# A change to a kernel

A Trainium2 kernel in raw Bass. Each change is traced through the code before it is run; then its result is given, and at the end why.

## The inputs

From the reference program:

~~~python
D_MODEL = 1024
BATCH = 1
SEQ = 512
DEPTH = 1
CHUNK = 64
N_META = 16
PAD = CHUNK - N_META
A_KDIM = 128
A_HEADS = D_MODEL // A_KDIM
A_FDIM = A_HEADS * A_KDIM
A_WIDTH = D_MODEL // 2
A_VDIM = A_WIDTH // A_HEADS
POOL_WINDOWS = (2, 4, 8, 16)
B_GROUPS = 4
B_WIDTH = D_MODEL // 2
B_GDIM = B_WIDTH // B_GROUPS
N_BRANCH = 2
SPLITS = (A_FDIM, 2 * A_FDIM, 2 * A_FDIM + A_WIDTH, 2 * A_FDIM + 2 * A_WIDTH,
          2 * A_FDIM + 2 * A_WIDTH + B_WIDTH, 2 * A_FDIM + 2 * A_WIDTH + B_WIDTH + D_MODEL)
IN_COLS = 2 * A_FDIM + 2 * A_WIDTH + B_WIDTH + N_BRANCH * D_MODEL
D_FF = ((8 * D_MODEL // 3 + 127) // 128) * 128
CONV_W = 3
EPS = 1e-6
DEPTH_2 = 2
HEAD_DIM = 64
N_Q_HEADS = 12
N_KV_HEADS_A = 4
N_MEM_HEADS = 4
N_MEM = 256
MIX_WIDTH = (N_Q_HEADS + N_MEM_HEADS) * HEAD_DIM
W_IN_A = (N_Q_HEADS + 2 * N_KV_HEADS_A + N_MEM_HEADS) * HEAD_DIM
W_IN_B = (3 * N_Q_HEADS + N_MEM_HEADS) * HEAD_DIM
WINDOW = 128
BLOCK = 128
GRID_W = 64
NA_ROWS_MAX = 8
NA_COLS = 16
def setup_inputs(seed=0):
    out = dict(first_inputs(seed))
    for name, value in second_inputs(seed + 1).items():
        if name != "x":
            out[name + "_2"] = value
    return out
def setup_inputs(seed=0):
    import zlib
    import numpy as np
    out = dict(_drawn_inputs(seed))
    spreads = {}
    factors = {'b_f': 8.0,
     'head_norm_g': 2.733,
     'conv_b': 8.0,
     'norm_mix_2': 6.479,
     'norm_ffn_2': 2.726,
     'norm_mem_2': 8.0,
     'norm_final_2': 2.875,
     'sink_a_2': 4.831}
    for name, (base, spread) in spreads.items():
        noise = np.random.default_rng([zlib.crc32(name.encode()), seed]).standard_normal(out[name].shape)
        drawn = base * np.exp(spread * noise) if base else spread * noise
        out[name] = __import__('jax').numpy.asarray(drawn.astype(out[name].dtype))
    for name, factor in factors.items():
        out[name] = (out[name] * factor).astype(out[name].dtype)
    return out
~~~

## The kernel

This version passes the check below. Parts that the changes do not touch are left out, as marked.

~~~python
from contextlib import ExitStack
import concourse.bass as bass
from concourse import mybir
from concourse.alu_op_type import AluOpType as ALU
ACT = mybir.ActivationFunctionType
AX = mybir.AxisListType
F32 = mybir.dt.float32
F32R = mybir.dt.float32r
U8 = mybir.dt.uint8
P = 128
D = 1024
KD = D // P
SEQ = 512
META = 16
T1 = META + SEQ
# ... lines 16 to 26 left out
FH = FT // 2
HD = 64
QH = 12
KVA = 4
MH = 4
AH = QH + MH
NMEM = 256
GRID_R, GRID_C = 8, 64
BC = GRID_C // 4
NEG = -1e30
SLOT = FH * P
UNIT = KD * P
def columns():
    at, n = {}, 0
    for name, width in (("lb0", 8), ("lb1", 8), ("norm1", 8), ("b_f", 8), ("head_g", 4), ("pool_scale", 4),
                        ("norm2", 8), ("conv_w", 3 * FT), ("conv_b", FT), ("final_g", 8), ("mix_g", 16),
                        ("ffn_g", 16), ("mem_g", 8), ("out_g", 8), ("sink", QH)):
        at[name] = n
# ... lines 45 to 48 left out
    at, n = {}, 0
    for name, width in (("ident", P), ("ones", P), ("pair_ones", P), ("restart", T1), ("first_counts", 64),
                        ("eps", 1), ("slopes", QH)):
        at[name] = n
# ... lines 53 to 55 left out
def build(nc, t):
    pc, cc = columns(), constant_columns()
    ctx = ExitStack()
    with ctx:
        def sem(name):
            return ctx.enter_context(nc.semaphore(name))
        fixed = [(nc.sbuf_usable_end - nc.sbuf_bytes_remaining + 31) // 32 * 32]
        def sb(at, name, shape, dt=F32):
            size = 1 if dt == U8 else 4
            for n in shape[1:]:
                size *= n
            x = nc.alloc_sbuf_tensor_at(name, shape, dt, offset=at[0])
            at[0] += (size + 31) // 32 * 32
            return x
        par = sb(fixed, "par", [P, pc["all"]])
        con = sb(fixed, "con", [P, cc["all"]])
        masks = sb(fixed, "masks", [P, LEVELS, P], U8)
        lbc = sb(fixed, "lbc", [P, 5, KD])
        stat = sb(fixed, "stat", [P, 13, 6])
# ... lines 75 to 80 stand in the diff
        w_lo = [sb(fixed, f"w_lo{i}", [P, SLOT], F32R) for i in range(2)]
        H = sb(fixed, "H", [P, KD, T1])
        z_hi = sb(fixed, "z_hi", [P, KD, T1], F32R)
        z_lo = sb(fixed, "z_lo", [P, KD, T1], F32R)
        region = fixed[0]
        at = [region]
# ... lines 87 to 93 left out
        scratch = at[0]
        at = [first_rows]
# ... lines 96 to 101 left out
        at = [scratch]
# ... lines 103 to 110 left out
        at = [scratch + 5 * 4 * T1]
# ... lines 112 to 114 left out
        at = [region + 2 * HEADS * 4 * T1]
        mix_hi = sb(at, "mix_hi", [P, KD, T1], F32R)
        mix_lo = sb(at, "mix_lo", [P, KD, T1], F32R)
        at = [region]
# ... lines 119 to 128 left out
        mz_hi = sb(at, "mz_hi", [P, KD, NMEM], F32R)
        mz_lo = sb(at, "mz_lo", [P, KD, NMEM], F32R)
        ur, vr = cv[0], cv[1]
        memory_end = at[0]
# ... lines 133 to 138 stand in the diff
        row_max = [sb(at, f"row_max{i}", [P, 4]) for i in range(3)]
        neg_max = [sb(at, f"neg_max{i}", [P, 4]) for i in range(3)]
        row_sum = [sb(at, f"row_sum{i}", [P, 4]) for i in range(3)]
        sink_exp = [sb(at, f"sink_exp{i}", [P, 4]) for i in range(3)]
        rsum = [sb(at, f"rsum{i}", [P, 4]) for i in range(3)]
        rpb_last = sb(at, "rpb_raw2", [P, GRID_R, 48])
        at = [region]
        q_pair = sb(at, "q_pair", [P, QH, SEQ], F32R)
        q_mem = sb(at, "q_mem", [P, MH, SEQ])
        y_heads = sb([region], "y_heads", [P, AH, SEQ])
        k_hi = sb(at, "k_hi", [P, QH, SEQ], F32R)
        k_lo = sb(at, "k_lo", [P, QH, SEQ], F32R)
        v_tok = sb(at, "v_tok", [P, 4, QH * HD])
# ... lines 152 to 163 stand in the diff
                          for kind, slots in (("hi", (1, 3, 6, 11)), ("lo", (2, 5, 7, 15))))
        at = [scratch]
        lf = sb(at, "lf", [P, T1])
        kk = sb(at, "kk", [P, T1])
        A = sb(at, "A", [P, T1])
        qe = sb(at, "qe", [P, SEQ])
        kd = sb(at, "kd", [P, META + 3 * P])
        X = [sb(at, f"X{i}", [P, T1]) for i in range(3)]
# ... lines 172 to 181 left out
        B = sb(at, "B", [P, T1])
# ... lines 183 to 187 left out
        ident = con[:, cc["ident"]:cc["ident"] + P]
# ... lines 189 to 192 left out
        def vec(name, i=0):
            return par[:, bass.ds(pc[name] + i, 1)]
# ... lines 195 to 209 left out
        used = sem("used")
# ... lines 211 to 214 left out
        def stage(prefix, *names):
            return {n: sem(f"{prefix}_{n}") for n in names}
# ... lines 217 to 224 left out
        class Round:
# ... lines 226 to 229 left out
            def at(self, name, count):
                return self.sems[name], count + self.base[name]
# ... lines 232 to 263 left out
        for half in "ab":
# ... lines 265 to 271 left out
        UNITS, WIDTHS = {}, []
        for name, count, width in STREAM:
# ... lines 274 to 293 left out
        def blocked(x):
            return x.rearrange("p (b r c) -> p b r c", r=GRID_R, b=4)
        def banks(i):
            return (ps[1][:, 1, :], ps[2][:, 0, :], ps[2][:, 1, :])[i % 3]
        def z_bank(k):
            i, b = ((1, 0), (1, 1), (2, 0), (2, 1), (3, 0), (3, 1), (1, 0), (1, 1))[k]
            return ps[i][:, b, :]
        def x_bank(c):
            return ps[(0, 2, 3, 2)[c]]
        def first_scale(column, rows=P):
# ... lines 304 to 309 stand in the diff
            return (ps[0][:, 0, :], ps[0][:, 1, :], ps[1][:, 0, :])[r][:, 0:4 * HD]
        def v_bank(l, half, c):
            if l == 0 or half:
                return ps[(0, 3)[c // 2]][:, c % 2, :]
# ... lines 314 to 318 left out
        def last_bank(m, half=0):
# ... lines 320 to 322 left out
            return (ur, vr)[m % 2]
        def last_scale(c):
            return stat[:, 5, c:c + 1]
        def span(memory, b):
# ... lines 327 to 334 stand in the diff
        CONV = SEQ + 4
        def conv_outs(s):
            if s == 0:
# ... lines 338 to 354 left out
        block = ctx.enter_context(nc.Block())
        def cols(w, c0, kt=KD, k0=0, width=P):
            return w[k0 * P:(k0 + kt) * P, bass.ds(c0, width)].rearrange("(k p) c -> p k c", p=P)
# ... lines 358 to 360 left out
        def _(sp):
            sp.dma_start(con[:, 0:P], t["constants"][:, 0:P]).then_inc(ident_loaded, 16)
            sp.dma_start(meta_rows[:, :], t["meta_tokens"]).then_inc(meta_loaded, 16)
            for c in range(CHUNKS):
                sp.dma_start(x_rows[:, c, :], t["x"][0, c * P:(c + 1) * P, :]).then_inc(x_loaded[c], 16)
            sp.dma_start(par[:, :], t["parameters"]).then_inc(par_loaded, 16)
            def load(n, s, src, kt=KD, width=P):
                sp.wait_ge(lo_done, n + 1)
                sp.dma_start(raw[s][:, 0:kt * width].rearrange("p (k c) -> p k c", k=kt), src)\
                  .then_inc(w_loaded[s], 16)
# ... lines 371 to 374 left out
            sp.dma_start(con[:, P:], t["constants"][:, P:]).then_inc(const_loaded, 16)
# ... lines 376 to 378 left out
            sp.dma_start(mask_rows[:, :], t["level_masks"]).then_inc(late_loaded, 16)
            sp.dma_start(pool_w[:, :, :], t["w_pool"][0].rearrange("g c d -> c g d")).then_inc(late_loaded, 16)
# ... lines 381 to 397 left out
            def ffn(tag, w_up, w_down):
                for b, half in enumerate("ab"):
                    if tag == "" and b == 1:
                        sp.wait_ge(used, UNITS["up_a"] + 2)
                        sp.dma_start(mem_rows[:, :, :], t["mem_2"][0].rearrange("(c p) d -> p c d", p=P))\
                          .then_inc(mem_loaded, 16)
                        sp.dma_start(att_con[:, :], t["attention_constants"]).then_inc(att_loaded, 16)
# ... lines 405 to 420 left out
            def bias_load(h, r):
                sp.wait_ge(*atts[1].at("bias", h - 2))
                for rq in range(GRID_R):
                    rows = slice(GRID_R - 1 - rq, 2 * GRID_R - 1 - rq)
                    sp.dma_start(rpb_raw[r][rq * BC:(rq + 1) * BC, :, :],
                                 t["rpb"][bass.ds(h, 1), :, rows, :].rearrange("o c r x -> (o c) r x"))\
                      .then_inc(rpb_loaded[r], 16)
            for l in range(2):
                w = (t["w_in_a_2"], t["w_in_b_2"])[l][0]
# ... lines 430 to 444 stand in the diff
                for i in range((2, 8)[l]):
                    load(n + i, i % 2, cols(w, qkw + width * (i * kt // KD), kt, i * kt % KD, width), kt, width)
                w_out, n = t["w_out_2"][l], UNITS[f"out{l}"]
                load(n, 0, cols(w_out, 0))
                load(n + 1, 1, cols(w_out, P))
                if l == 1:
                    with sp.Fori(0, QH // 3 - 1) as g:
                        for r in range(3):
                            bias_load(3 * g + (3 + r), r)
# ... lines 454 to 457 left out
            for c in range(CHUNKS):
                sp.wait_ge(last[("out_dve", "out_pool")[c % 2]], c // 2 + 1)
                sp.wait_ge(last["out_act"], c + 1)
                sp.dma_start(t["out"][0, c * P:(c + 1) * P, :], out_rows[:, c, :]).then_inc(out_sent, 16)
            sp.wait_ge(out_sent, 16 * CHUNKS)
        @block.gpsimd
        def _(pool):
            for s, count in ((lo_done, 2), (used, 2), (ps_free[0], 1), (ps_free[1], 1), (mx["scan"], 1),
                             (mx["turn"], 1), (mx["score_read"], 2), (mx["o"], 1), (mx["o_read"], 1),
                             (brs["mixed"], 2), (brs["lo"], 2), (f1["lo"], 1)):
                pool.nop().then_inc(s, count)
            for name, count in ATT_START.items():
                pool.nop().then_inc(atts[0][name], count)
# ... lines 471 to 477 left out
            pool.memset(pin[:, :, 0:PADC], 0.0).then_inc(pools["step"], 1)
            pool.wait_ge(masks_ready, 1)
            pool.memset(pool_a[:, :], 0.0).then_inc(pools["step"], 1)
            pool.memset(pool_b[:, :], 0.0).then_inc(pools["step"], 1)
            steps = 3
            for g, w in enumerate(WINDOWS):
                pool.wait_ge(ps_free[g % 2], FREED["pinog"][g % 2] + 2 + g // 2)
                src, lag = pin[:, g, :], 1
                for r in range(g + 1):
                    dst = (pool_a, pool_b)[r % 2]
                    pool.wait_ge(pools["step"], steps)
                    pool.tensor_tensor(dst[:, lag:], src[:, lag:], src[:, 0:PADC + T1 - lag], ALU.add)\
                        .then_inc(pools["step"], 1)
                    steps += 1
                    src, lag = dst[:, :], 2 * lag
                pool.wait_ge(pools["step"], steps)
                c0 = cc["first_counts"] + 16 * g
                pool.tensor_tensor(src[:, PADC:PADC + 16], src[:, PADC:PADC + 16], con[:, c0:c0 + 16], ALU.mult)\
                    .then_inc(pools["step"], 1)
                pool.tensor_scalar(src[:, PADC + 16:], src[:, PADC + 16:], 1.0 / w, 1.0, ALU.mult, ALU.mult)\
                    .then_inc(pools["step"], 1)
                steps += 2
                pool.wait_ge(pools["step"], steps)
# ... lines 501 to 521 left out
            def ffn_low(s, tokens):
                for b in range(2):
# ... lines 524 to 526 left out
                    with pool.Fori(0, FH) as j:
                        body(j)
            ffn_low(f1, SEQ)
            for l in range(2):
                s = atts[l]
                pool.wait_ge(used, UNITS[("mem", "qk1")[l]] + 2)
                pool.memset(q_mem[HD:, :, :], 0.0).then_inc(s["zero"], 1)
                pool.wait_ge(*s.at("zero", 1))
                pool.wait_ge(att_loaded, 16)
# ... lines 536 to 544 stand in the diff
                        pool.wait_ge(rpb_loaded[r], 128 * g + 128)
                        pool.wait_ge(*s.at("ls", 4 * h - 8))
                        at_ = 0
                        for v, (first, n) in enumerate(((1, 2), (0, 3), (0, 2))):
# ... lines 549 to 563 stand in the diff
            for half in range(2):
                c = 2 * half + 1
                pool.wait_ge(last["inv"], 6 * half + 6)
                pool.tensor_scalar(out_rows[:, c, 0:DONE], out_rows[:, c, 0:DONE], last_scale(c), 1.0,
                                   ALU.mult, ALU.mult).then_inc(last["out_pool"], 1)
        @block.scalar
        def _(act):
            def split_hi(n, s, width=UNIT):
                act.wait_ge(w_loaded[s], (n - s) * 8 + 16)
                act.wait_ge(used, n + 1)
                act.activation(w_hi[s][:, 0:width], raw[s][:, 0:width], ACT.Copy).then_inc(hi_done, 1)
# ... lines 575 to 621 left out
            def qf_step(h):
                split_hi(n + 2 * h + 2, 0)
                act.wait_ge(used, n + 2 * h + 3)
                act.activation(two(sig[:, :]), out528(0), ACT.Sigmoid).then_inc(qs["sig"], 1)
                split_hi(n + 2 * h + 3, 1)
                act.wait_ge(used, n + 2 * h + 4)
# ... lines 628 to 631 left out
            def logarithms(h):
                act.wait_ge(mx["scan"], h + 1)
                act.activation(lf[:, :], qf[:, 2 * h + 1, :], ACT.Ln, scale=lbc[:, 1, h:h + 1],
                               bias=lbc[:, 0, h:h + 1]).then_inc(mx["ln"], 1)
            def log_keys(h):
                act.wait_ge(mx["sub"], LEVELS * h)
                act.wait_ge(mx["k"], h + 1)
                act.activation(B[:, :], kk[:, :], ACT.Ln, bias=tiny[:, :]).then_inc(mx["log_k"], 1)
# ... lines 640 to 642 left out
            act.activation(lbc[:, 2:4, :], lbc[:, 0:2, :], ACT.Exp).then_inc(lb_step, 1)
# ... lines 644 to 650 left out
            act.wait_ge(used, n + 6)
# ... lines 652 to 655 left out
            with act.Fori(0, 2) as i:
                for s in range(2):
                    split_hi(n + 2 * i + s + 2, s)
                    act.wait_ge(used, n + 2 * i + s + 3)
                    act.activation(two(pin[:, 2 * i + s, PADC:]), out528(s), ACT.Copy).then_inc(ps_free[s], 1)
            def expo(h, l):
# ... lines 662 to 664 left out
                act.activation(x[:, lo:], x[:, lo:], ACT.Exp).then_inc(mx["exp"], 1)
            def first_decays(h):
# ... lines 667 to 669 left out
                act.activation(kd[:, :], kd[:, :], ACT.Exp).then_inc(mx["kd_exp"], 1)
                expo(h, 2)
            for j in range(4):
# ... lines 673 to 676 left out
                act.wait_ge(used, n + j + 7)
# ... lines 678 to 683 left out
            def head(h):
# ... lines 685 to 689 left out
                act.activation(qe[:, :], A[:, META:], ACT.Exp).then_inc(mx["qe_exp"], 1)
                act.activation(dec[:, 0:3], A[:, META + P - 1:META + 3 * P:P], ACT.Exp).then_inc(mx["qe_exp"], 1)
                if h and h % 2 == 0:
                    squared(h // 2 - 1)
                act.wait_ge(used, n + 2 * h + 3)
# ... lines 695 to 801 left out
            def last_squares():
# ... lines 803 to 824 left out
                for half in range(2):
                    lo = half * HALF_SEQ
                    act.wait_ge(last["add"], half + 1)
# ... lines 828 to 876 left out
            def memory_keys(l, t_):
                act.wait_ge(used, n + 4 * l + t_ + 3)
# ... lines 879 to 900 left out
            def layer(l):
                n, freed = UNITS[f"qk{l}"], FREED[f"qk{l}"]
                queries, keys, s = 6, (2, 6)[l], atts[l]
                def rounded_heads(m):
                    act.wait_ge(*s.at("scaled", m + 1))
# ... lines 906 to 910 left out
                for m in range(queries + keys + 2):
# ... lines 912 to 919 left out
                    act.wait_ge(used, n + m + 3)
                    if 2 <= m < queries + keys:
                        act.wait_ge(*s.at("q_lo", m - 1))
                    for j in range(2):
                        heads = ps[half][j * HD:(j + 1) * HD, 0:1, :]
                        if m < queries:
                            x = act.activation(scaled_heads[half][0:HD, j:j + 1, :], heads, ACT.Copy, scale=HD ** -0.5)
                        elif m < queries + keys:
                            for rows in (slice(0, HD), slice(HD, P)):
                                x = act.activation(scaled_heads[half][rows, j:j + 1, :], heads, ACT.Copy)
                        else:
                            head = 2 * (m - queries - keys) + j
# ... lines 932 to 953 stand in the diff
                    _, width = span(memory, b)
                    act.wait_ge(*s.at("t", 4 * h + (b + 1)))
                    act.wait_ge(*s.at("y", 4 * h + (b - 1)))
                    act.activation(pts[b % 2][:, 0:width], ps[3][:, b % 2, 0:width], ACT.Copy).then_inc(s["pa"], 1)
                def step(h, r, n_, g):
                    mid, back = 1 <= n_ <= AH, 2 <= n_ < AH + 2
                    memory = n_ - 1 >= QH
                    if back:
                        copy(h - 2, n_ - 2 >= QH, 0)
                    if mid:
                        act.wait_ge(*s.at("neg", h))
                        if l == 0 and not memory:
                            act.activation(sink_exp[(r + 2) % 3][:, :], neg_max[(r + 2) % 3][:, :], ACT.Exp,
                                           bias=vec("sink", h - 1))
                        exps(h - 1, (r + 2) % 3, memory, (0,))
                    for b in (1, 2):
                        if back:
# ... lines 971 to 977 stand in the diff
                residual_squares(f"out{l}", SEQ, norm_f[l], lambda k: vec("ffn_g", KD * l + k))
                if l == 0:
                    ffn("0", SEQ, ffn2[0], norm_a1, norm_f0, g=lambda k: vec("mix_g", KD + k), order=1)
# ... lines 981 to 984 left out
        @block.vector
        def _(dve):
            def split_lo(n, s, width=UNIT):
                dve.wait_ge(hi_done, n + 1)
                dve.tensor_tensor(w_lo[s][:, 0:width], raw[s][:, 0:width], w_hi[s][:, 0:width].bitcast(F32),
                                  ALU.subtract).then_inc(lo_done, 1)
# ... lines 991 to 998 left out
            def row_inverse(first, count, done, squared):
# ... lines 1000 to 1010 left out
                dve.tensor_scalar(f, f, -0.5, 1.5, ALU.mult, ALU.add).then_inc(n1["inv"], 1)
# ... lines 1012 to 1049 left out
            def norm_inverse(s, tokens):
# ... lines 1051 to 1053 left out
                dve.tensor_scalar(v, ps[2][0:width, 0, 0:n], 1.0 / D, EPS, ALU.mult, ALU.add).then_inc(s["inv"], 1)
# ... lines 1055 to 1061 left out
                dve.tensor_scalar(f, f, -0.5, 1.5, ALU.mult, ALU.add).then_inc(s["inv"], 1)
# ... lines 1063 to 1070 left out
            def late_inverse(s, tokens, row=0, done=1, roots=1):
# ... lines 1072 to 1080 left out
                dve.tensor_scalar(f, f, -0.5, 1.5, ALU.mult, ALU.add).then_inc(s["inv"], 1)
# ... lines 1082 to 1089 left out
            def scan(h):
                dve.wait_ge(mx["ln"], h + 1)
                dve.tensor_tensor_scan(A[:, :], restart, lf[:, :], 0.0, ALU.mult, ALU.add).then_inc(mx["scan"], 1)
            def keys(h):
# ... lines 1094 to 1096 left out
                dve.tensor_scalar(kk[:, :], qf[:, 2 * h + 1, :], lbc[:, 2, h:h + 1], lbc[:, 1, h:h + 1],
                                  ALU.mult, ALU.add).then_inc(mx["k"], 1)
# ... lines 1099 to 1106 left out
            dve.tensor_tensor(lbc[:, 0, :], lbc[:, 2, :], lbc[:, 3, :], ALU.add).then_inc(lb_step, 1)
# ... lines 1108 to 1112 left out
            dve.tensor_scalar(lbc[:, 1, :], lbc[:, 0, :], -1.0, 1.0, ALU.mult, ALU.add).then_inc(lb_step, 1)
            dve.tensor_scalar(lbc[:, 2, :], lbc[:, 0, :], 1.0, -1.0, ALU.mult, ALU.add).then_inc(lb_step, 1)
# ... lines 1115 to 1122 left out
            dve.wait_ge(used, n + 6)
# ... lines 1124 to 1129 left out
            def sub(h, l):
                x = x_of(h, l)
                left, right, _ = halves(x[:, :], l)
                _, aright, ref = halves(A[:, :], l)
                bleft, _, _ = halves(B[:, :], l)
# ... lines 1135 to 1169 left out
            def head(h):
                def mul_right(l):
                    _, right, _ = halves(x_of(h, l)[:, :], l)
                    _, qright, _ = halves(qf[:, 2 * h, :], l)
# ... lines 1174 to 1281 left out
            def residual(name, tokens, sems, g=None, twice=False, order_in=None, order_out=None):
# ... lines 1283 to 1287 left out
                def add(m, s, i):
# ... lines 1289 to 1339 left out
            def last_residual():
# ... lines 1341 to 1351 left out
                for half in range(2):
# ... lines 1353 to 1355 left out
                    dve.tensor_tensor(tile, tile, ps[1][:, half, 0:HALF_SEQ], ALU.add).then_inc(last["add"], 1)
                    dve.wait_ge(last["add"], half + 1)
# ... lines 1358 to 1363 left out
                    dve.tensor_scalar(v, ps[0][:, 1, c:c + 2], 1.0 / D, EPS, ALU.mult, ALU.add).then_inc(last["inv"], 1)
# ... lines 1365 to 1371 left out
                    dve.tensor_scalar(f, f, -0.5, 1.5, ALU.mult, ALU.add).then_inc(last["inv"], 1)
# ... lines 1373 to 1378 left out
            def ffn(tag, tokens, s, norm, own, before=None, between=None, **scales):
                for b, half in enumerate("ab"):
# ... lines 1381 to 1384 left out
                    def body(j, width, first=False):
# ... lines 1386 to 1392 left out
                        dve.wait_ge(used, n + 2 * j + 3)
                        if tag == "":
# ... lines 1395 to 1401 left out
                            dve.scalar_tensor_tensor(cv[1][:, 0:SEQ], ub[:, 3:3 + SEQ], w[1], cv[0][:, 0:SEQ],
                                                     ALU.mult, ALU.add).then_inc(s["conv"], 1)
                            dve.wait_ge(*s.at("conv", 3 * jj + 2))
                            dve.scalar_tensor_tensor(cv[2][:, 0:SEQ], ub[:, 2:2 + SEQ], w[0], cv[1][:, 0:SEQ],
                                                     ALU.mult, ALU.add).then_inc(s["conv"], 1)
# ... lines 1407 to 1417 left out
                        dve.wait_ge(used, n + 2 * j + 4)
# ... lines 1419 to 1440 left out
            def memory_values(l):
                dve.wait_ge(used, n + 4 * l + 6)
                dve.tensor_copy(mv[:, 2 * l:2 * l + 2, :], ps[0][:, :, 0:NMEM]).then_inc(ps_free[0], 1)
# ... lines 1444 to 1456 left out
            dve.tensor_scalar(stat[:, 6, 0:4], stat[:, 10, 0:4], 1.0 / D, EPS, ALU.mult, ALU.add).then_inc(s["inv"], 1)
# ... lines 1458 to 1475 left out
            def layer(l):
                s = atts[l]
                n, freed = UNITS[f"qk{l}"], FREED[f"qk{l}"]
                first_key, keys = 6, (2, 6)[l]
                def scaled(m):
# ... lines 1481 to 1489 left out
                    dve.tensor_tensor(tiles, tiles, att_scale[0:rows, 0:SEQ].rearrange("p (o n) -> p o n", o=1)
                                      .to_broadcast([rows, 2, SEQ]), ALU.mult).then_inc(s["scaled"], 1)
                def rest_heads(m):
# ... lines 1493 to 1499 left out
                    dve.tensor_tensor(lo, tile, hi.bitcast(F32), ALU.subtract).then_inc(s["q_lo"], 1)
                pairs = (5, 7)[l]
# ... lines 1502 to 1504 left out
                for m in range(2 * pairs):
                    if 1 <= m <= first_key + keys:
                        rest_heads(m - 1)
                    split_lo(n + m + 2, m % 2, WIDTHS[n + m + 2])
                    if m == 0:
# ... lines 1510 to 1528 stand in the diff
                    dve.wait_ge(*s.at("s", 4 * h + (b + 1)))
# ... lines 1530 to 1550 stand in the diff
                    rb = (r + 1) % 3
                    if front:
                        dve.wait_ge(*s.at("t", 4 * h - 8))
                        if banded:
                            dve.wait_ge(*s.at("bias", h + 1))
                            scored(h, 0)
# ... lines 1557 to 1569 left out
                    if done:
                        dve.wait_ge(*s.at("inv", h - 2))
                        dve.wait_ge(*s.at("y", 4 * h - 8))
                        dve.tensor_tensor(y_slot(h - 3), chunked(y_bank(r), 4),
                                          rsum[r][:, :].rearrange("p (c o) -> p c o", o=1)
                                                       .to_broadcast([P, 4, HD]), ALU.mult).then_inc(s["out"], 1)
# ... lines 1576 to 1588 left out
                        copy(h - 2, back_memory, 3)
                    if banded:
                        biased(h, r, 3)
                        dve.wait_ge(*s.at("ls", 4 * h + 4))
# ... lines 1593 to 1605 stand in the diff
                                      ALU.subtract).then_inc(s["lo"], 1)
                residual(f"out{l}", SEQ, norm_f[l], lambda k: vec("ffn_g", KD * l + k), order_in=l)
                if l == 0:
                    ffn("0", SEQ, ffn2[0], norm_a1, norm_f0, g=lambda k: vec("mix_g", KD + k), order_out=1)
# ... lines 1610 to 1614 left out
        def _(pe):
# ... lines 1616 to 1631 left out
            def gemm(name, tokens, count, hi, lo, kt=KD, tile_ready=None, outs_of=None, after_unit=None, in_unit=None):
                n, freed = UNITS[name], FREED[name]
                def pair(i, tile_ready):
                    for s in range(2):
# ... lines 1636 to 1655 left out
                        x.then_inc(used, 1)
# ... lines 1657 to 1733 left out
            for i in range(4):
# ... lines 1735 to 1748 left out
                value_products([(ps[1], 0, 0)]).then_inc(used, 1)
# ... lines 1750 to 1767 left out
            def scores(h, tt, x, l=None):
                if x is None:
                    lhs, rhs = kk, qf[:, 2 * h, :]
                else:
                    lhs, rhs = x, x[:, :]
                bank = ps[2][:, tt % 2, :]
                if tt <= 4:
                    pe.matmul(ps[3][0:META, 1, tt * META:(tt + 1) * META], lhs[:, 0:META], rhs[:, 0:META],
                              start=True, stop=True)
                for c in range(CHUNKS):
                    lo = META + c * P
                    if x is None:
                        out, queries = bank[:, c * P:(c + 1) * P], rhs[:, lo:lo + P]
                    else:
                        out = bank[:, c * P // 2:(c + 1) * P // 2].rearrange("p (n h) -> p n h", h=2 ** l)
                        queries = right_halves(rhs[:, lo:lo + P], l)
                    x_ = pe.matmul(out, lhs[:, lo:lo + P], queries, start=True, stop=True)
                x_.then_inc(mx["turn"], 1)
# ... lines 1786 to 1865 left out
            def branch_pair(i):
                for s in range(2):
# ... lines 1868 to 1872 left out
                    x.then_inc(used, 1)
# ... lines 1874 to 1895 left out
            branch_tile(0, 0, 3).then_inc(used, 1)
# ... lines 1897 to 1899 left out
            x.then_inc(used, 1)
# ... lines 1901 to 1920 left out
            def last_gemm(tile_ready):
# ... lines 1922 to 1938 left out
                for m in range(KD - 1):
# ... lines 1940 to 1956 left out
                    x.then_inc(used, 1)
                pe.wait_ge(ps_free[1], freed[1] + 4)
                pe.wait_ge(lo_done, n + KD + 2)
                for half in range(2):
# ... lines 1961 to 1970 left out
                    x.then_inc(used, 1)
# ... lines 1972 to 1983 left out
            for l in range(2):
                for s in range(2):
# ... lines 1986 to 1990 left out
                    x.then_inc(used, 1)
# ... lines 1992 to 2001 left out
                for s in range(2):
# ... lines 2003 to 2010 left out
                    x.then_inc(used, 1)
                if l == 0:
                    norm_spread(norm_a0, SEQ)
            def layer(l):
                if l == 0:
                    gemm("qk0", SEQ, 5, z_hi, z_lo, KD, late_tile(norm_a0))
                else:
                    gemm("qk1", SEQ, 7, z_hi, z_lo, KD, late_tile(norm_a1), None,
# ... lines 2019 to 2025 stand in the diff
                        pe.wait_ge(fin_x, KD)
                    for i in range(count):
                        pe.wait_ge(lo_done, n + count * half + i + 3)
                        for kk_ in range(kt):
                            k = kt * i + kk_
                            for zz, ww, a, b in ((z_hi, w_hi, k == 0, False), (z_lo, w_hi, False, False),
                                                 (z_hi, w_lo, False, k == KD - 1)):
                                for c in range(4):
                                    if l and not half and c == 3 and a:
# ... lines 2035 to 2060 stand in the diff
                    pe.wait_ge(*s.at("exp", 4 * h + (b + 1)))
# ... lines 2062 to 2068 stand in the diff
                    if b == 0:
                        pe.wait_ge(*s.at("out", h - 2))
                    pe.wait_ge(*(s.at("pd", h + 1) if b == 3 else s.at("pa", 3 * h + (b + 1))))
                    for j in range(width // P):
                        block = key_block(memory, b, j)
                        if memory:
                            v = mv[:, 2 * l + block, (n_ - QH) * HD:(n_ - QH + 1) * HD]
# ... lines 2076 to 2080 left out
                def step(h, r, n_, g):
                    front, back = n_ < AH, 2 <= n_ < AH + 2
                    kv, back_kv, last_kv = (h, h - 2, h - 3) if l else (g, g - 1 if r < 2 else g, g - 1)
                    rb, memory = (r + 1) % 3, n_ - 2 >= QH
                    if n_ == 2:
                        pe.wait_ge(*s.at("va", (1, 2)[l]))
                        pe.wait_ge(*s.at("vd", (1, 2)[l]))
                    for b in range(4):
                        if front:
                            pe.wait_ge(*s.at("ls", 4 * h + (b - 2)))
                        if back:
                            turn(h - 2, rb, memory, b)
                        if front:
                            scores(h, r, n_, b, kv)
                        if b == 0 and n_ >= 3:
# ... lines 2096 to 2102 stand in the diff
                        pe.wait_ge(*s.at("lo", 1))
                    for c in range(4):
                        x = pe.transpose(turn_bank(k)[:, c * P:(c + 1) * P],
                                         y_heads[:, 2 * k, c * P:(c + 1) * P], ident)
# ... lines 2107 to 2187 left out
~~~

## The check

Each version is built for the chip and then run in the instruction-level simulator with its race detector on. The run must end, and the outputs must be finite and agree with the reference within bounds. A version can fail by a data race, a semaphore race, a deadlock, NaN or inf, wrong values, a read of memory that it has not written, or a refusal by the build. The simulator fills memory that was never written with NaN and refuses most reads of bytes that still belong to an earlier tile.

## Change 1, to the kernel above

~~~diff
--- before.py
+++ after.py
@@ -75,6 +75,7 @@
         carrier = sb(fixed, "carrier", [P, 1])
         tiny = sb(fixed, "tiny", [P, 1])
         minus = sb(fixed, "minus", [P, 4])
+        tails = [fixed[0] + 4 * SLOT * i + 4 * UNIT for i in (0, 1, 4, 5)]
         raw = [sb(fixed, f"raw{i}", [P, SLOT]) for i in range(2)]
         w_at = [fixed[0] + 4 * SLOT * i for i in range(2)]
         w_hi = [sb(fixed, f"w_hi{i}", [P, SLOT], F32R) for i in range(2)]
@@ -133,6 +134,7 @@
         assert at[0] <= scratch
         out_rows = sb([ffn_end], "out_rows", [P, CHUNKS, D])
         at = [scratch + 5 * 4 * T1]
+        mk_at = at[0]
         mk = sb(at, "mk", [P, 2 * MH, NMEM])
         mv = sb(at, "mv", [P, 2 * 2, NMEM])
         att_con = sb(at, "att_con", [P, 3 * P + 3 * 48])
@@ -152,12 +154,18 @@
         assert at[0] <= scratch
         scaled_heads = [sb([scratch + i * 4 * 2 * T1], f"scaled_heads{i}", [P, 2, SEQ]) for i in range(2)]
         att_scale = sig
-        bias = [sb([scratch], "bias0", [P, GRID_R * (48 + 32 + 32)])]
+        first_bias = sb([scratch], "bias0", [P, GRID_R * (48 + 32 + 32)])
+        ls_first = sb([scratch + 2 * 4 * T1], "ls0", [P, 4, 3 * P])
+        assert 4 * 4 * 3 * P <= 3 * 4 * T1
+        ls_second = [sb([tails[b]], f"ls1_{b}", [P, 3 * P]) for b in range(4)]
         rpb_raw = [sb([w_at[i] + 4 * UNIT], f"rpb_raw{i}", [P, GRID_R, 48]) for i in range(2)] + [rpb_last]
         assert at[0] <= scratch
         at = [fixed[0] - 2 * 4 * KD * T1]
-        ls = [sb(at, f"ls{i}", [P, 4, 3 * P]) for i in range(3)]
-        bias += [sb(at, f"bias{i}", [P, GRID_R * (48 + 32 + 32)]) for i in range(1, 3)]
+        ls_third = sb(at, "ls2", [P, 4, 3 * P])
+        last_bias = sb(at, "bias2", [P, GRID_R * (48 + 32 + 32)])
+        k_lo_unused = region + 4 * SEQ * (AH + QH + KVA)
+        bias = [(first_bias, sb([(k_lo_unused, mk_at)[l]], f"bias1_{l}", [P, GRID_R * (48 + 32 + 32)]), last_bias)
+                for l in range(2)]
         pts = [sb(at, f"pts{i}", [P, 3 * P]) for i in range(2)]
         assert at[0] <= fixed[0]
         pin_hi, pin_lo = ([sb([region + slot * 4 * T1], f"pin_{kind}{g}", [P, T1], F32R) for g, slot in enumerate(slots)]
@@ -304,6 +312,8 @@
             return stat[0:rows, 5, column:column + 1]
         def turned_memory(k):
             return ps[2 + k % 4 // 2][:, k % 2, k // 4 * NMEM:(k // 4 + 1) * NMEM]
+        def ls(r, b):
+            return (ls_first[:, b, :], ls_second[b][:, :], ls_third[:, b, :])[r]
         def y_slot(head):
             return chunked(y_heads[:, head // 2 * 2, :], 4)[:, :, head % 2 * HD:(head % 2 + 1) * HD]
         def y_bank(r):
@@ -327,8 +337,8 @@
             return (0, NMEM) if memory else ((P, 2 * P), (0, 3 * P), (0, 3 * P), (0, 2 * P))[b]
         def key_block(memory, b, j):
             return j if memory else max(b - 1, 0) + j
-        def head_steps(eng, step):
-            for h in range(AH + 3):
+        def head_steps(eng, step, first=0):
+            for h in range(first, AH + 3):
                 step(h, h % 3, h, h // 3)
         def pieces(tokens):
             return (6, T1 // 6) if tokens == T1 else (4, P)
@@ -430,15 +440,12 @@
                 qkw = (QH + (KVA, QH)[l]) * HD
                 vw = (KVA, QH)[l] * HD
                 n = UNITS[f"qk{l}"]
-                load(n, 0, cols(w, 0))
-                load(n + 1, 1, cols(w, P))
-                if l == 1:
-                    sp.wait_ge(used, n + 2)
-                    for r in range(3):
-                        bias_load(r, r)
-                with sp.Fori(0, qkw // (2 * P) - 1) as i:
-                    load(n + 2 * i + 2, 0, cols(w, i * (2 * P) + 2 * P))
-                    load(n + 2 * i + 3, 1, cols(w, i * (2 * P) + 3 * P))
+                for i in range(qkw // (2 * P)):
+                    if l == 1 and 2 <= i < 5:
+                        sp.wait_ge(used, n + 2)
+                        bias_load(i - 2, i - 2)
+                    load(n + 2 * i, 0, cols(w, i * (2 * P)))
+                    load(n + 2 * i + 1, 1, cols(w, i * (2 * P) + P))
                 for s in range(2):
                     load(n + qkw // P + s, s, cols(w, qkw + vw + s * P))
                 n, kt, width = UNITS[f"v{l}"], (4, 2)[l], (KVA * HD, 384)[l]
@@ -536,9 +543,9 @@
                 pool.wait_ge(*s.at("q_lo", (8, 12)[l]))
                 def biases(h, g, r):
                     if l == 0:
-                        if h >= 2:
+                        if h >= 3:
                             pool.wait_ge(*s.at("ls", 4 * h - 8))
-                        pool.tensor_tensor(bias[r][:, 0:3 * P], att_con[:, 0:3 * P],
+                        pool.tensor_tensor(bias[l][r][:, 0:3 * P], att_con[:, 0:3 * P],
                                            con[:, bass.ds(cc["slopes"] + h, 1)].to_broadcast([P, 3 * P]),
                                            ALU.mult).then_inc(s["bias"], 1)
                     else:
@@ -549,15 +556,16 @@
                             x0 = first * BC
                             mask = att_con[:, 3 * P + 48 * v + x0:3 * P + 48 * v + x0 + n * BC]
                             x = pool.tensor_tensor(
-                                bias[r][:, at_:at_ + n * P].rearrange("p (n r c) -> p n r c", n=n, r=GRID_R),
+                                bias[l][r][:, at_:at_ + n * P].rearrange("p (n r c) -> p n r c", n=n, r=GRID_R),
                                 rpb_raw[r][:, :, x0:x0 + n * BC].rearrange("p r (n c) -> p n r c", n=n),
                                 mask.rearrange("p (n o c) -> p n o c", n=n, o=1)
                                     .to_broadcast([P, n, GRID_R, BC]), ALU.add)
                             at_ += n * P
                         x.then_inc(s["bias"], 1)
                 biases(0, 0, 0)
+                biases(1, 0, 1)
                 pool.wait_ge(used, UNITS[f"out{l}"] + 2)
-                for h in range(1, QH):
+                for h in range(2, QH):
                     biases(h, h // 3, h % 3)
                 ffn_low(ffn2[l], SEQ)
             pool.wait_ge(last["rows"], KD - 1)
@@ -932,22 +940,16 @@
                             x = act.activation(q_mem[0:HD, head:head + 1, :], heads, ACT.Copy, scale=HD ** -0.5)
                     x.then_inc(ps_free[half], 1)
                 n = UNITS[f"v{l}"]
-                for half in range((1, 2)[l]):
-                    count, width = ((2, KVA * HD), (4, 384))[l]
-                    for i in range(count - 1):
-                        m = count * half + i
-                        split_hi(n + m + 2, i % 2, WIDTHS[n + m + 2])
+                def values_taken(half, count, width):
                     act.wait_ge(used, n + count * (half + 1) + 2)
                     for c in range(2):
                         x = act.activation(v_tok[:, c, half * width:(half + 1) * width],
                                            v_bank(l, half, c)[:, 0:width], ACT.Identity, scale=token_scale(l, c))
                     x.then_inc(atts[l]["va"], 1)
-                    m = count * (half + 1) - 1
-                    split_hi(n + m + 2, 1, WIDTHS[n + m + 2])
                 def exps(h, r, memory, blocks):
                     for b in blocks:
                         lo, width = span(memory, b)
-                        act.activation(ls[r][:, b, lo:lo + width], ls[r][:, b, lo:lo + width], ACT.Exp,
+                        act.activation(ls(r, b)[:, lo:lo + width], ls(r, b)[:, lo:lo + width], ACT.Exp,
                                        bias=neg_max[r][:, b:b + 1], accum_out=row_sum[r][:, b:b + 1])\
                            .then_inc(s["exp"], 1)
                 def copy(h, memory, b):
@@ -971,7 +973,17 @@
                             copy(h - 2, n_ - 2 >= QH, b)
                         if mid:
                             exps(h - 1, (r + 2) % 3, memory, ((1,), (2, 3))[b - 1])
-                head_steps(act, step)
+                for half in range((1, 2)[l]):
+                    count, width = ((2, KVA * HD), (4, 384))[l]
+                    final = half == (0, 1)[l]
+                    for i in range(count):
+                        m = count * half + i
+                        if i == count - 1:
+                            if final:
+                                step(1, 1, 1, 0)
+                            values_taken(half, count, width)
+                        split_hi(n + m + 2, i % 2, WIDTHS[n + m + 2])
+                head_steps(act, step, 2)
                 for k in range(KD):
                     act.wait_ge(*s.at("turned", k + 1))
                     act.activation(mix_hi[:, k, 0:SEQ], turn_bank(k), ACT.Copy).then_inc(s["hi"], 1)
@@ -1510,19 +1522,13 @@
                         dve.wait_ge(*norm_a[l].at("copied", 1))
                     scaled(m)
                 n = UNITS[f"v{l}"]
-                for half in range((1, 2)[l]):
-                    count, width = ((2, KVA * HD), (4, 384))[l]
-                    for i in range(count - 1):
-                        m = count * half + i
-                        split_lo(n + m + 2, i % 2, WIDTHS[n + m + 2])
+                def values_taken(half, count, width):
                     dve.wait_ge(used, n + count * (half + 1) + 2)
                     for c in range(2, 4):
                         x = dve.tensor_scalar(v_tok[:, c, half * width:(half + 1) * width],
                                               v_bank(l, half, c)[:, 0:width], token_scale(l, c), 1.0,
                                               ALU.mult, ALU.mult)
                     x.then_inc(s["vd"], 1)
-                    m = count * (half + 1) - 1
-                    split_lo(n + m + 2, 1, WIDTHS[n + m + 2])
                 if l == 0:
                     dve.wait_ge(att_loaded, 16)
                 def scored(h, b):
@@ -1530,21 +1536,36 @@
                 def biased(h, r, b):
                     lo, width = span(False, b)
                     at_ = (0, 2 * P, 2 * P, 5 * P)[b] if l else lo
-                    dve.tensor_tensor_reduce(ls[r][:, b, lo:lo + width], banks(r + b)[:, 0:width],
-                                             bias[r][:, at_:at_ + width], 1.0, 3 * NEG, ALU.add, ALU.max,
+                    dve.tensor_tensor_reduce(ls(r, b)[:, lo:lo + width], banks(r + b)[:, 0:width],
+                                             bias[l][r][:, at_:at_ + width], 1.0, 3 * NEG, ALU.add, ALU.max,
                                              row_max[r][:, b:b + 1]).then_inc(s["ls"], 1)
                 def taken(h, r, b):
                     dve.wait_ge(*s.at("s", 4 * h + (b + 1)))
-                    dve.tensor_copy(ls[r][:, b, 0:NMEM], banks(r + b)[:, 0:NMEM]).then_inc(s["ls"], 1)
+                    dve.tensor_copy(ls(r, b)[:, 0:NMEM], banks(r + b)[:, 0:NMEM]).then_inc(s["ls"], 1)
                 def largest(h, r, b):
                     dve.wait_ge(*s.at("ls", 4 * h + (b + 1)))
-                    dve.tensor_reduce(row_max[r][:, b:b + 1], ls[r][:, b, 0:NMEM], AX.X, ALU.max)\
+                    dve.tensor_reduce(row_max[r][:, b:b + 1], ls(r, b)[:, 0:NMEM], AX.X, ALU.max)\
                        .then_inc(s["max"], 1)
                 def copy(h, memory, b):
                     _, width = span(memory, b)
                     dve.wait_ge(*s.at("t", 4 * h + (b + 1)))
                     dve.wait_ge(*s.at("y", 4 * h + (b - 1)))
                     dve.tensor_copy(pts[1][:, 0:width], ps[3][:, 1, 0:width]).then_inc(s["pd"], 1)
+                def negated(h, r):
+                    if l == 0:
+                        dve.scalar_tensor_tensor(neg_max[r][:, :], row_max[r][:, :], vec("sink", h), minus[:, :],
+                                                 ALU.max, ALU.mult).then_inc(s["neg"], 1)
+                    else:
+                        dve.scalar_tensor_tensor(neg_max[r][:, :], row_max[r][:, :], -2.0, row_max[r][:, :],
+                                                 ALU.mult, ALU.add).then_inc(s["neg"], 1)
+                def front_blocks(h, blocks):
+                    dve.wait_ge(*s.at("bias", h + 1))
+                    for b in blocks:
+                        scored(h, b)
+                        biased(h, h, b)
+                    if 3 in blocks:
+                        dve.wait_ge(*s.at("ls", 4 * h + 4))
+                        negated(h, h)
                 def step(h, r, n_, g):
                     banded, front, back, done = n_ < QH, n_ < AH, 2 <= n_ < AH + 2, n_ >= 3
                     back_memory = n_ - 2 >= QH
@@ -1593,13 +1614,24 @@
                     elif front:
                         largest(h, r, 3)
                         dve.wait_ge(*s.at("max", 4 * (n_ - QH) + 4))
-                    if banded and l == 0:
-                        dve.scalar_tensor_tensor(neg_max[r][:, :], row_max[r][:, :], vec("sink", h), minus[:, :],
-                                                 ALU.max, ALU.mult).then_inc(s["neg"], 1)
-                    elif front:
-                        dve.scalar_tensor_tensor(neg_max[r][:, :], row_max[r][:, :], -2.0, row_max[r][:, :],
-                                                 ALU.mult, ALU.add).then_inc(s["neg"], 1)
-                head_steps(dve, step)
+                    if front:
+                        if banded:
+                            negated(h, r)
+                        else:
+                            dve.scalar_tensor_tensor(neg_max[r][:, :], row_max[r][:, :], -2.0, row_max[r][:, :],
+                                                     ALU.mult, ALU.add).then_inc(s["neg"], 1)
+                for half in range((1, 2)[l]):
+                    count, width = ((2, KVA * HD), (4, 384))[l]
+                    final = half == (0, 1)[l]
+                    for i in range(count):
+                        m = count * half + i
+                        if final:
+                            first = 8 * i // count
+                            front_blocks(first // 4, range(first % 4, first % 4 + 8 // count))
+                        if i == count - 1:
+                            values_taken(half, count, width)
+                        split_lo(n + m + 2, i % 2, WIDTHS[n + m + 2])
+                head_steps(dve, step, 2)
                 for k in range(KD):
                     dve.wait_ge(*s.at("hi", k + 1))
                     dve.tensor_tensor(mix_lo[:, k, 0:SEQ], turn_bank(k), mix_hi[:, k, 0:SEQ].bitcast(F32),
@@ -2019,7 +2051,24 @@
                          lambda: norm_sum(norm_a1, SEQ), lambda: norm_spread(norm_a1, SEQ))
                 n, freed, s = UNITS[f"v{l}"], FREED[f"out{l}"], atts[l]
                 count, kt, width = ((2, 4, KVA * HD), (4, 2, 384))[l]
+                def scores(h, r, n_, b, kv):
+                    memory = n_ >= QH
+                    _, width = span(memory, b)
+                    bank = banks(r + b)[:, 0:width]
+                    if memory:
+                        x = pe.matmul(bank, q_mem[:, n_ - QH, b * P:(b + 1) * P], mk[:, MH * l + n_ - QH, :],
+                                      start=True, stop=True)
+                    else:
+                        lo = key_block(False, b, 0) * P
+                        for keys, first in ((k_hi, True), (k_lo, False)):
+                            x = pe.matmul(bank, q_pair[:, n_, b * P:(b + 1) * P], keys[:, kv, lo:lo + width],
+                                          start=first, stop=not first)
+                    x.then_inc(s["s"], 1)
                 for half in range((1, 2)[l]):
+                    final = half == (0, 1)[l]
+                    if l and half:
+                        pe.wait_ge(*s.at("va", 1))
+                        pe.wait_ge(*s.at("vd", 1))
                     if l == 0 or half:
                         pe.wait_ge(ps_free[0], freed[0] + 1)
                     if l == 0:
@@ -2035,26 +2084,13 @@
                                         pe.wait_ge(ps_free[1], freed[1] + 1)
                                     x = pe.matmul(v_bank(l, half, c)[:, 0:width], zz[:, k, c * P:(c + 1) * P],
                                                   ww[i % 2][:, kk_ * width:(kk_ + 1) * width], start=a, stop=b)
+                            if final:
+                                h, block = divmod(kt * i + kk_, 4)
+                                if k == 0:
+                                    pe.wait_ge(*s.at("q_lo", (8, 12)[l]))
+                                pe.wait_ge(*s.at("ls", 4 * h + (block - 2)))
+                                scores(h, h, h, block, (0, h)[l])
                         x.then_inc(used, 1)
-                pe.wait_ge(*s.at("scaled", (10, 14)[l]))
-                pe.wait_ge(*s.at("q_lo", (8, 12)[l]))
-                pe.wait_ge(*s.at("zero", 1))
-                if l:
-                    pe.wait_ge(*s.at("va", 1))
-                    pe.wait_ge(*s.at("vd", 1))
-                def scores(h, r, n_, b, kv):
-                    memory = n_ >= QH
-                    _, width = span(memory, b)
-                    bank = banks(r + b)[:, 0:width]
-                    if memory:
-                        x = pe.matmul(bank, q_mem[:, n_ - QH, b * P:(b + 1) * P], mk[:, MH * l + n_ - QH, :],
-                                      start=True, stop=True)
-                    else:
-                        lo = key_block(False, b, 0) * P
-                        for keys, first in ((k_hi, True), (k_lo, False)):
-                            x = pe.matmul(bank, q_pair[:, n_, b * P:(b + 1) * P], keys[:, kv, lo:lo + width],
-                                          start=first, stop=not first)
-                    x.then_inc(s["s"], 1)
                 def turn(h, r, memory, b):
                     _, width = span(memory, b)
                     lo = span(memory, b)[0]
@@ -2062,7 +2098,7 @@
                     pe.wait_ge(*(s.at("pd", h) if b == 1 else s.at("pa", 3 * h + (0, 0, 1, 2)[b])))
                     for j in range(width // P):
                         x = pe.transpose(ps[3][:, b % 2, j * P:(j + 1) * P],
-                                         ls[r][:, b, lo + j * P:lo + (j + 1) * P], ident)
+                                         ls(r, b)[:, lo + j * P:lo + (j + 1) * P], ident)
                     x.then_inc(s["t"], 1)
                 def values(h, r, memory, b, kv, n_):
                     _, width = span(memory, b)
@@ -2096,7 +2132,9 @@
                             values(h - 3, r, n_ - 3 >= QH, 3, last_kv, n_ - 3)
                         elif b and back:
                             values(h - 2, rb, memory, b - 1, back_kv, n_ - 2)
-                head_steps(pe, step)
+                pe.wait_ge(*s.at("scaled", (10, 14)[l]))
+                pe.wait_ge(*s.at("zero", 1))
+                head_steps(pe, step, 2)
                 pe.wait_ge(*s.at("out", AH))
                 for k in range(KD):
                     if k == 7:
~~~

### Trace

1. The hunks in diff order.
 - `tails`: four byte offsets in `raw0`, `raw1`, `w_lo0`, `w_lo1`.
 - `mk_at`: start of `mk`.
 - `ls` is split into `ls_first` (scratch), `ls_second` (tails) and `ls_third` (z). `bias` becomes per layer, with slot 1 in unused `k_lo` (l=0) or old `mk` (l=1).
 - `ls(r, b)` is an accessor; `head_steps` gains `first`.
 - SP: the qk loads are unrolled and `bias_load` 0..2 moves to i=2..4.
 - Pool: `biases(1)` runs before the `used` wait; the l=0 guard becomes `h >= 3`.
 - ACT: `step(1)` is placed before the last `values_taken`.
 - DVE: `front_blocks` for h=0,1 are interleaved with the v units.
 - PE: `scores` of h=0,1 are inside the v loop; the `scaled` and `zero` waits move after it.

2. Sizes. D_FF is 2816, so 22 tiles and FH=11. SLOT is 1408 floats and UNIT 1024. A tail is 384 floats, 1536 bytes, exactly `[P, 3 * P]`. `rpb_raw` 0 and 1 use `w_at`, taken after `raw`, so they are the w_hi tails (indices 2, 3), disjoint from 0, 1, 4, 5. `ls_first` spans scratch+4224 to scratch+10368, below `mk_at` at scratch+10560. A bias is 896 floats, 3584 bytes. Layer 0's `mk` is 4*256*4 = 4096 bytes. `k_lo` starts at 4*SEQ*(AH+QH) past `region`, and layer 0 uses KVA=4 of its 12 heads, so the unused part has 16384 bytes. Everything fits.

3. Does a weight unit write a tail while `ls1_*` lives there? qk and out units are 8*128 = 1024 floats, v0 is 4*256 = 1024, v1 is 2*384 = 768. None passes UNIT. Earlier full-width down units: DVE reaches `front_blocks` after many `hi_done` waits, and ACT's `split_hi` had waited `used`, so the PE reads of the w_lo tails and the ACT reads of the raw tails are ordered before. The following ffn's full-width loads wait `lo_done` of units that DVE splits after its attention steps. Closed.

4. `ls_first` overlaps `scaled_heads1` (scratch+4224 to +8320). Is a scaled head still being read? DVE writes `ls(0, b)` after `s.at("bias", h + 1)`. Pool increments `bias` only after `q_lo` 8 or 12, which is the last `rest_heads`, itself after ACT's rounding. ACT's later tiles (m >= queries+keys) go to `q_mem`. `bias0` over `scaled_heads0` has the same `q_lo` wait. If `sig` lay under `ls_first`, its readers in `scaled` precede on DVE itself. Closed.

5. `bias1_0` in `k_lo`: l=0 writes two key tiles, four heads, and `scores` uses kv up to 3. The region's older memory operands were read by PE before qk0, and `q_lo` 8 follows those products. `bias1_1` over layer 0's `mk`: layer 1 reads `mk[:, MH * l + n_ - QH, :]`, entries 4..7. Pool writes after layer 1's `q_lo` 12, long after layer 0's matmuls. Closed.

6. What stays in z: `ls2`, `bias2`, `pts`. The v matmuls still read z_hi and z_lo. Pool's `biases(2)` follows `used, UNITS[f"out{l}"] + 2`, all v units. DVE writes `ls2` at step 2 after `bias` 3. ACT's `pts` copy waits for `t`, which PE issues after the v loop, and the Trainium skill states that matmuls complete in program order. The dropped l=0 wait for h=2 asked for `ls` 0; h=3 still waits for 4, the last read of slot 0.

7. PSUM. `banks` are ps1[1], ps2[0], ps2[1]. The interleaved v half (l=0, or l=1 half 1) uses ps0 and ps3. The open v accumulation groups and the score groups are in different banks, so a `start=True` clears none of the others' bits; the skill states that `first_mm` covers one bank.
 The `scaled` wait now comes late: may PE write ps1 while ACT still copies the final qk tile? `q_lo` 8 is DVE's `rest_heads(7)` at m=8, before `scaled(9)`, so it does not order ACT's m=9 copy. That copy reads `ps[half][..., 0:1, :]`, bank 0 of ps1; scores use bank 1. No shared bank. As `y_bank` 2, ps1[0] is written in `head_steps`, after the `scaled` wait. For l=1, half 0 may use the score banks, and the new `va` 1 and `vd` 1 waits precede half 1. Closed.

8. Score ring. The index is 4h+b and the bank is (h+b)%3, equal to the index mod 3. Index k needs `ls` of k-3, a count of k-2 = `4 * h + (block - 2)`. For h=0: -2,-1,0,1; for h=1: 2,3,4,5. Step 2 asks for 6. The numbering continues.

9. Does l=0 hang? `split_lo` ran for v units 0 and 1 at m=8, 9. PE unit 0 (wait `lo_done` n+3) runs index 0..3. DVE's `front_blocks(0, 0..3)` takes them, then `split_lo(n+2)`, which needs ACT's `split_hi(n+2)` and `used` n+3, unit 0 finished. PE unit 1 (`lo_done` n+4, already met) runs index 4..7 against DVE's `front_blocks(1, 0..3)`. ACT runs `step(1)`, needing `neg` 1 from `front_blocks(0)`, then `values_taken` at `used` n+4. No cycle.

10. l=1, half 1. DVE pieces: i=0 is h0 blocks 0,1; i=1 is 2,3 and `negated(0)`; i=2 is h1 0,1; i=3 is 2,3. PE unit n+4 has index 0,1 and waits for -2,-1. Unit n+5: index 2,3 wait for 0,1, DVE i=0. Unit n+6 needs `lo_done` n+9: `split_lo(n+6)` at DVE i=0, whose `split_hi` needs `used` n+7, unit n+4; index 4,5 wait for 2,3. Unit n+7 needs the split at i=1; index 6,7 wait for 4,5, from i=1 and i=2. Each edge points backwards. ACT's `step(1)` at i=3 uses `neg` 1 from i=1.

11. SP: for l=1, `qkw` is 1536, six pairs; l=0 has four. `bias_load` 0..2 follow `used, n + 2`, which frees the w_hi tails, and wait `bias` -2..0, as their form requires no earlier bias. Later bias loads wait for h-2. The out1 loads before them need `lo_done` of DVE half 1 i=0 and i=1, needing `bias` 1, whose rows are already queued. No cycle.

12. Skipped steps. PE steps 0 and 1 held only scores (`back` starts at 2, `values` at 2 or 3). ACT step 0 does nothing; step 1 is called once. DVE steps 0 and 1 held front work, replaced by `front_blocks`; the dropped `t` waits are 4h-8 = -8 and -4. Lines 1557 to 1569 are not printed; the printed `back` and `done` flags are false there. `row_max` is written by four `biased` before `negated`, behind `ls` 4h+4. `n_ == 2` still waits for `va` and `vd` before ps3 and ps0 are reused.

13. Operands read early: `scores` of h=0,1 reads `q_pair`, `k_hi`, `k_lo`, all complete at `q_lo` 8 or 12, waited at k==0. `q_mem` and its `zero` are needed only from n_=12, after the later waits. The accessor's slices are SBUF F32 tiles of the old shape.

14. Weighing. No fault was reached. The riskiest access is the score write into ps1 before ACT has drained the last qk tile; `heads = ps[half][j*HD:(j+1)*HD, 0:1, :]` keeps that drain in bank 0. What remains is unprinted lines. The forecast is a pass.

Verdict before the run: it passes the check (chance of passing: 82 in 100).

### Result

The version failed with a data race.

~~~text
RaceCondition: Single-core race (core 0)
WRITE(ls0_133) without proper synchronization with prior op READ(sig_81) which is DVE instruction #865, but this WRITE is only synchronized with DVE instructions through #862.
Prior Instruction I-5167 : DVE TensorTensor wait:S[ps_free1]>=63 out=[dt.float32@q_mem_125_set+1024:[[2048, 64], [1, 1024]]] in=[dt.float32@q_mem_125_set+1024:[[2048, 64], [1, 1024]], dt.float32@sig_81_set:[[528, 64], [0, 2], [1, 512]]] op=AluOpType.mult  update:S[att_scaled]++1
Current Instruction I-5175 : DVE TENSOR_TENSOR_REDUCE_ADD_MAX wait:S[att_s]>=15 out=[dt.float32@ls0_133_set+768:[[1536, 128], [1, 384]], dt.float32@row_max0_108_set+2:[[4, 128], [1, 1]]] in=[dt.float32@ps2_set+512:[[1024, 128], [1, 384]], dt.float32@bias0_132_set:[[896, 128], [1, 384]], -3000000000000000300000000000000, 1] isa_opcode=174 verify=True op_name=TENSOR_TENSOR_REDUCE_ADD_MAX rd1_en=True subdim=0 shape=CustomDveShape.TTSS imm2=0.0 row=1 perf_max=0 stateful=False 
  Fil
~~~

## Trying a fix

The message says that DVE's write of `ls0`, offset 768 (block 2, head 0), overlaps `sig`, still read by DVE #865. That instruction is `scaled` of the last `q_mem` tile; the write is synchronized only through DVE #862. `bias0` at offset 0 marks layer 0, where layer 1 would read from 256. Block 2 covers scratch+7296 to +8832, so `sig` likely starts in it. Program order alone does not close this; step 4 assumed it did. `front_blocks` reaches `bias` 1 through `q_lo` 8, from `rest_heads(7)`, which precedes `scaled(9)`. The line placing `ls_first` at `scratch + 2 * 4 * T1` set it off. Before its first write DVE has to wait for every `scaled`: 10, and 14 in layer 1, where `q_lo` 12 has the same gap. `front_blocks` serves both. The message is cut after "Fil".

~~~diff
--- before.py
+++ after.py
@@ -1560,4 +1560,5 @@
                                                  ALU.mult, ALU.add).then_inc(s["neg"], 1)
                 def front_blocks(h, blocks):
+                    dve.wait_ge(*s.at("scaled", (10, 14)[l]))
                     dve.wait_ge(*s.at("bias", h + 1))
                     for b in blocks:
~~~

The wait makes all reads of `att_scale` complete before `ls_first` is written, in both layers. PE already waits for the same totals, 10 and 14, and DVE issues every `scaled` before `front_blocks`, so neither a wrong count nor a cycle is expected. No space changes. The remaining risk is a second overlap that the first stop hid, in the tails, in `bias1_0` and `bias1_1`, or in scratch tiles on left-out lines. Chance of passing: 76 in 100.

The patched version passed the check.

The run confirms that the added wait orders every `scaled` before the first `ls_first` write in layer 0; the patched version was not run on a chip. The try was wrong to see the same gap in layer 1. There `front_blocks` runs only in half 1, after `values_taken` of half 0 has waited for `used` of that half's last unit. PE ran that unit behind `lo_done` n+6, which a `split_lo` issued after `scaled(13)` raises, so layer 1 was ordered without the new wait. Where `sig` starts was a guess at left-out lines. The patch cures the fault and keeps all of the change. One wait before the v loop would also do, since later calls repeat it.

## Why change 1 failed

The deciding rule comes from the message: program order between two DVE compute instructions does not count as synchronization. Previously `ls` lay outside scratch, and PE waited for all of `scaled` before any score, so DVE's later `s` waits carried that order too. On a chip, harm is unlikely: the Trainium skill calls the VectorE queue strict FIFO, and blocks 0 and 1 stand between the pair.

The trace in hindsight. Step 4 raised the right suspicion and closed it wrongly: "If `sig` lay under `ls_first`, its readers in `scaled` precede on DVE itself." That took issue order on one queue for completion order.

Where `sig` lies is on left-out lines, and the overlap is known from the message. The printed code did show the missing order: `att_scale = sig`, `then_inc(s["scaled"], 1)`, and a `front_blocks` waiting only on `bias`, then `s`. Step 7 already noted that `q_lo` 8 comes before `scaled(9)`, but used this only for the PSUM copy. Step 1 also saw PE's `scaled` wait move behind the loop, and no step followed what that wait had ordered for DVE's later writes. Step 14 then ranked the wrong access as riskiest.

To carry over. When a buffer moves onto an operand that the same engine has read, or a wait that ordered the two moves later, the write needs an explicit drain of that engine or a wait, directly or through another engine, for a semaphore raised by the last read or by a later compute instruction of that engine; queue order alone does not satisfy this checker.
